# A change to a kernel

A Trainium2 kernel in raw Bass. Each change is traced through the code before it is run; then its result is given, and at the end why.

## The inputs

From the reference program:

~~~python
D_MODEL = 2048
BATCH = 1
SEQ = 256
DEPTH = 1
A_HEADS = 16
A_KV_HEADS = 4
A_HEAD_DIM = 64
A_GROUP = A_HEADS // A_KV_HEADS
WINDOW = 128
A_BLOCK = 128
A_Q_WIDTH = A_HEADS * A_HEAD_DIM
A_KV_WIDTH = A_KV_HEADS * A_HEAD_DIM
N_BUCKETS = 32
MAX_DISTANCE = 128
B_HEADS = 4
B_KEY_DIM = 128
B_VAL_DIM = 256
B_QK_WIDTH = B_HEADS * B_KEY_DIM
B_V_WIDTH = B_HEADS * B_VAL_DIM
B_GATE_RANK = 16
B_GATE_TAU = 16.0
B_CHUNK = 64
D_FF = -(-(8 * D_MODEL) // (3 * 256)) * 256
EPS = 1e-6
NEG_INF = -1e30
IN_SPLITS = (A_Q_WIDTH, A_KV_WIDTH, A_KV_WIDTH,
             B_QK_WIDTH, B_QK_WIDTH, B_V_WIDTH, B_GATE_RANK, B_V_WIDTH,
             D_MODEL, D_MODEL)
IN_WIDTH = sum(IN_SPLITS)
CHUNK = 64
Q_BLOCK = 128
CONV_WIDTH = 1024
CONV_K = 3
MLA_HEADS = 16
Q_LORA = 512
KV_LORA = 512
QK_NOPE = 128
QK_ROPE = 64
V_HEAD = 128
MLA_WIDTH = MLA_HEADS * V_HEAD
ROPE_THETA = 10000.0
MEM_TOKENS = 256
MEM_HEADS = 4
MEM_HEAD_DIM = 256
MEM_WIDTH = MEM_HEADS * MEM_HEAD_DIM
def setup_inputs(seed=0):
    out = dict(first_inputs(seed))
    for name, value in second_inputs(seed + 1).items():
        if name != "x":
            out[name + "_2"] = value
    return out
def setup_inputs(seed=0):
    import zlib
    import numpy as np
    out = dict(_drawn_inputs(seed))
    spreads = {}
    factors = {'norm_mix_g': 3.198,
     'sinks': 20.586,
     'b_gate': 3.283,
     'gla_norm_g': 7.158,
     'norm_ffn_g': 3.615,
     'norm_g_2': 4.453,
     'mla_q_norm_g_2': 39.067,
     'mla_kv_norm_g_2': 45.684,
     'mla_qn_nope_g_2': 40.134,
     'mla_qn_rope_g_2': 56.894,
     'mla_kn_nope_g_2': 42.416,
     'mla_kn_rope_g_2': 60.505,
     'mem_norm_g_2': 36.856,
     'mem_qn_g_2': 38.818,
     'mem_kn_g_2': 44.351}
    for name, (base, spread) in spreads.items():
        noise = np.random.default_rng([zlib.crc32(name.encode()), seed]).standard_normal(out[name].shape)
        drawn = base * np.exp(spread * noise) if base else spread * noise
        out[name] = __import__('jax').numpy.asarray(drawn.astype(out[name].dtype))
    for name, factor in factors.items():
        out[name] = (out[name] * factor).astype(out[name].dtype)
    return out
~~~

## The kernel

This version passes the check below. Parts that the changes do not touch are left out, as marked.

~~~python
from contextlib import ExitStack, contextmanager
import numpy as np
import concourse.bass as bass
from concourse import mybir
ALU = mybir.AluOpType
ACT = mybir.ActivationFunctionType
AX = mybir.AxisListType
F32 = mybir.dt.float32
F32R = mybir.dt.float32r
I32 = mybir.dt.int32
P = 128
S = 256
T = S // P
D = 2048
KT = D // P
CW = 512
NEG = -1e30
EPS = 1e-6
AH, AKV, AD = 16, 4, 64
# ... lines 20 to 23 left out
FF = 5632
# ... lines 25 to 35 left out
MH, DN, DR, DV = 16, 128, 64, 128
EH, ED = 4, 256
C2 = {}
# ... lines 39 to 41 left out
    C2[_n] = _o
# ... lines 43 to 49 left out
GCOL = {}
_o = 0
for _n, _w in GAINS:
    GCOL[_n] = _o
# ... lines 54 to 57 left out
BIASW = 384
BCOPY = 16
def shape_constants():
# ... lines 61 to 71 left out
    at, cols, o = {}, [], 0
    for name, a in parts.items():
        a = np.asarray(a, np.float32)
        at[name] = (o, a.shape[1])
# ... lines 76 to 92 left out
    def at(self, k=0):
        v = self.n + k
        return v if self.i is None else v + self.i * self.stride
    def next(self, by=1):
        self.n += by
        return self.at()
# ... lines 99 to 108 left out
        for c, by in counts.items():
            c.i, c.stride = i, by
        yield i
        for c, by in counts.items():
            assert c.n - starts[c] == by, (c.n - starts[c], by)
    for c, by in counts.items():
        c.i, c.stride, c.n = None, 0, starts[c] + n * by
def need(eng, sem, value):
    if isinstance(value, int) and value <= 0:
        return
    eng.wait_ge(sem, value)
class Chunk:
    def __init__(self, name, x, x0, kts, per, w, weight, col, step=0):
        self.name, self.x, self.x0, self.kts, self.per, self.w = name, x, x0, kts, per, w
        self.stacked = name in STACKED
# ... lines 124 to 130 stand in the diff
    def pairs(name, x, x0, kts, weight, col, n=D // CW):
        return (name, n // 2, [Chunk(name, x, x0, kts, 2, CW, weight, col + k * CW, 2 * CW) for k in range(2)])
    out = []
    out += [one("qa", "A", 0, KT, "w_in", C1["qa"]), one("qa", "A", 0, KT, "w_in", C1["qa"] + CW)]
    out += [one("kva", "A", 0, KT, "w_in", C1["ka"])]
    out += [one("qb", "A", 0, KT, "w_in", C1["qb"]), one("kb", "A", 0, KT, "w_in", C1["kb"])]
    out += [one("vb", "A", 0, KT, "w_in", C1["vb"] + k * CW) for k in range(2)]
    out += [one("ob", "A", 0, KT, "w_in", C1["ob"] + k * CW) for k in range(2)]
    out += [one("glow", "A", 0, KT, "w_in", C1["glow"], w=RANK, per=16)]
    for ks in ((0, 1, 2), (3,)):
        out += [one("gate_a", "A", 0, KT, "w_in", C1["ga"] + k * CW) for k in ks]
# ... lines 142 to 180 left out
def build(nc, ap, out, scratch):
    SEG = segments()
    ALL = [(c, k) for _, n, cs in SEG for k in range(n) for c in cs]
    with ExitStack() as ctx:
        def sb(name, shape, dt=F32):
            return ctx.enter_context(nc.sbuf_tensor(name, shape, dt))
        def sem(name):
            return ctx.enter_context(nc.semaphore(name))
# ... lines 189 to 194 left out
        xres = sb("xres", [P, T, D])
        stage = sb("stage", [P, 4, CW])
        work = sb("work", [P, 2048])
        etmp = sb("etmp", [P, T, CW])
# ... lines 199 to 210 left out
        def area(kb, nkb):
            return arena[:, int(kb * 256):int((kb + nkb) * 256)]
# ... lines 213 to 239 left out
        ff_rows = area(0, 44).rearrange("p (i q m) -> p i q m", i=FF // CW, q=4)
        mem_squares = area(44, 4).rearrange("p (t b n) -> p t b n", t=T, b=4)
        mem_rows = area(48, 4).rearrange("p (t q n) -> p t q n", t=T, q=4)
        mem_turn = area(48, 4).rearrange("p (a k c) -> p k a c", k=4, c=32)
        xres_squares = [area(8 * k, 4).rearrange("p (t b n) -> p t b n", t=T, b=4) for k in range(3)]
        xres_rows = [area(8 * k + 4, 4).rearrange("p (t q n) -> p t q n", t=T, q=4) for k in range(3)]
        xres_turn = [area(8 * k + 4, 4).rearrange("p (a k c) -> p k a c", k=4, c=32) for k in range(3)]
        squares = stage[:].rearrange("p (z h) (b t n) -> p z (h b) t n", z=2, b=2, t=T)
# ... lines 248 to 252 left out
        cgt = area(0, 4).rearrange("p (t n) -> p t n", t=T)
        bgt = area(4, 4).rearrange("p (t n) -> p t n", t=T)
        vT = arena[:, 8 * 256:8 * 256 + 4 * (S + 2)].rearrange("p (k s) -> p k s", k=4)
# ... lines 256 to 264 stand in the diff
        total_rows = area(16, 16).rearrange("p (k q m) -> p k q m", k=4, q=4)
        total_turn = area(16, 16).rearrange("p (j q t k c) -> p j t k q c", j=4, q=4, t=T, k=4)
        side3 = area(0, 16).rearrange("p (k t n) -> p k t n", k=4, t=T)
# ... lines 268 to 294 left out
        def cols(x, k):
            return x[:, k] if len(x.shape) == 4 else x[:, :, k * CW:(k + 1) * CW]
        acc = [ctx.enter_context(nc.psum_tensor(f"acc{i}", [P, T, 512], F32)) for i in range(2)]
        bankt = ctx.enter_context(nc.psum_tensor("banks", [P, 4, 512], F32))
        landed = [sem(f"landed{i}") for i in range(RAW)]
        hi_done, lo_done = sem("hi_done"), sem("lo_done")
        w_used = sem("w_used")
        acc_free = [sem("acc_free0"), sem("acc_free1")]
        unit_src, unit_done, unit_free = sem("unit_src"), sem("unit_done"), sem("unit_free")
        act_req, act_done = sem("act_req"), sem("act_done")
        step = sem("step")
        astep = sem("astep")
        x_first = [sem(f"x_first{k}") for k in range(2)]
        x_in = [sem(f"x_in{k}") for k in range(4)]
        c_in, g_in, small_in = sem("c_in"), sem("g_in"), sem("small_in")
        ident_in, first_gain_in = sem("ident_in"), sem("first_gain_in")
        b_in, b_row, b_ready = sem("b_in"), sem("b_row"), sem("b_ready")
        gla_in, mem_in, fin_in = sem("gla_in"), sem("mem_in"), sem("fin_in")
        squares_done = sem("squares_done")
        x_split, ff_split, part_done = sem("x_split"), sem("ff_split"), sem("part_done")
# ... lines 315 to 326 stand in the diff
            w = ap[c.weight]
            col = c.col if c.step == 0 else c.col + i * c.step
            v = w.rearrange("(k p) n -> p k n", p=P)[:, g * c.per:(g + 1) * c.per, :]
            return v[:, :, bass.ds(col, c.w)]
        @block.sync
        def _(sp):
            def x_quarter(k):
                sp.dma_start(cols(xres, k), cols(ap["x"].rearrange("(t p) n -> p t n", p=P), k)).then_inc(x_in[k], 16)
            def constants():
                sp.dma_start(cst[:, P:], ap["const"][:, P:]).then_inc(c_in, 16)
                o = 0
                for nm, rows in GAINS[1:]:
                    sp.dma_start(grow[o:o + rows, :], ap[nm].rearrange("(r p) -> r p", p=P)).then_inc(g_in, 16)
                    o += rows
                sp.dma_start(onehot, ap["onehot"]).then_inc(b_in, 16)
                sp.dma_start(rel_b, ap["rel_bias"]).then_inc(b_in, 16)
                sp.dma_start(bmask, ap["bias_mask"]).then_inc(b_in, 16)
                sp.dma_start(sinks[:], ap["sinks"].rearrange("(a n) -> a n", a=1).to_broadcast([P, AH])).then_inc(small_in, 16)
                sp.dma_start(rope_g[:, 0, :], ap["mla_qn_rope_g_2"].rearrange("(a n) -> a n", a=1).to_broadcast([P, DR])).then_inc(small_in, 16)
                sp.dma_start(rope_g[:, 1, :], ap["mla_kn_rope_g_2"].rearrange("(a n) -> a n", a=1).to_broadcast([P, DR])).then_inc(small_in, 16)
                for t in range(T):
                    sp.dma_start(posi[:, t:t + 1], ap["positions_2"].rearrange("(t p a) -> t p a", p=P, a=1)[t]).then_inc(small_in, 16)
# ... lines 349 to 399 stand in the diff
                def granule(dst_size, src, shape):
                    need(sp, lo_done, G.at(1 - RAW))
                    s = G.slot(RAW)
                    dst = raw[:, s, 0:dst_size].rearrange("p (k n) -> p k n", k=shape)
                    sp.dma_start(dst, src).then_inc(landed[s], 16)
# ... lines 405 to 409 left out
                    if G.i is None and G.n == RAW:
                        constants()
                def body(i):
# ... lines 413 to 458 stand in the diff
                else:
                    with engine_loop(sp, n, {G: sum(c.grans for c in chunks)}) as i:
                        body(i)
                if name == "kva":
                    sp.wait_ge(b_ready, 16)
                    for q in range(0, P, BCOPY):
                        shifted = bass.AP(scratch.tensor, P - 1 - q, [[BIASW, BCOPY], [P * (BIASW + 1), AH], [1, 2 * P]])
                        sp.dma_start(bias_t[q:q + BCOPY], shifted).then_inc(b_ready, 16)
            for k in range(3):
                sp.wait_ge(out_ready, k + 1)
                sp.dma_start(out.rearrange("(t p) n -> p t n", p=P)[:, :, k * CW:(k + 1) * CW],
                             xres[:, :, k * CW:(k + 1) * CW]).then_inc(stored, 16)
            for t in range(T):
# ... lines 472 to 477 stand in the diff
            mm = pe.matmul
            def granule(c, g, bank, first_k=0, last_k=None):
                pe.wait_ge(lo_done, G.at(1))
# ... lines 481 to 544 left out
            def activations():
                XS.n += 1
                pe.wait_ge(x_split, XS.n)
# ... lines 548 to 866 left out
            def mla_pair(ks, uq, ukv, *others, turn=False):
# ... lines 868 to 889 left out
                for h, t, o in both:
                    rows = slice(h * DR, (h + 1) * DR)
# ... lines 892 to 942 left out
        class Walk:
# ... lines 944 to 965 left out
            def some(self, n):
                self.ahead(min(n, self.head(self.next - 1, None) - self.part))
# ... lines 968 to 1006 left out
        def _(act):
# ... lines 1008 to 1012 left out
            A = Count()
# ... lines 1014 to 1047 left out
            def high_turned(dst, turned, kt):
                for t in range(T):
                    ins = act.activation(XH[dst][:, kt:kt + 4, t * P:(t + 1) * P].rearrange("p k (q c) -> p k q c", q=4),
                                         turned[:, t], ACT.Copy)
                ins.then_inc(act_done, 1)
                W.R.next()
# ... lines 1054 to 1074 left out
            def plain(n=1):
                for _ in range(n):
                    W.split_next()
                    done_chunk()
# ... lines 1079 to 1087 left out
            def softmax(heads, width, x=work):
                for h in range(heads):
                    act.wait_ge(act_req, W.R.at(1))
                    w, o = width(h)
                    act.activation(x[:, o:o + w], x[:, o:o + w], ACT.Exp, bias=sm[:, 16 + h:17 + h],
                                          accum_out=sm[:, 24 + h:25 + h]).then_inc(act_done, 1)
# ... lines 1094 to 1133 left out
            for g in range(AKV):
                for b in range(T):
# ... lines 1136 to 1139 left out
                    act.wait_ge(act_req, W.R.at(1))
                    act.activation(sm[:, 32:36], sm[:, 28:32], ACT.Exp).then_inc(act_done, 1)
# ... lines 1142 to 1153 left out
                    act.wait_ge(act_req, W.R.at(1))
                    act.activation(XH["B"][:, 2 * g:2 * g + 2, b * P:(b + 1) * P],
                                   W.bank()[:, 0:S].rearrange("p (k s) -> p k s", k=2), ACT.Copy).then_inc(act_done, 1)
# ... lines 1157 to 1159 left out
            for t in range(T):
                act.wait_ge(act_req, W.R.at(1 + t))
                act.activation(gtmp[:, t, :], gtmp[:, t, :], ACT.Exp, scale=-1.0).then_inc(astep, 1)
            for t in range(T):
                act.wait_ge(astep, A.next())
                act.activation(gtmp[:, t, :], gtmp[:, t, :], ACT.Ln, bias=1.0).then_inc(act_done, 1)
                W.R.next()
            skip_units(T)
            for t in range(T):
                W.back(2)
                act.wait_ge(unit_done, W.U.at(1))
                act.wait_ge(act_req, W.R.at(1))
                act.activation(gtmp[:, 0, :], W.bank(), ACT.Exp, scale=1.0 / TAU)
                act.activation(gtmp[:, 1, :], W.bank(), ACT.Exp, scale=-1.0 / TAU).then_inc(act_done, 1)
# ... lines 1174 to 1176 left out
                act.wait_ge(act_req, W.R.at(1))
                act.activation(gtmp[:, 0, :], W.bank(), ACT.Exp, scale=1.0 / TAU).then_inc(act_done, 1)
# ... lines 1179 to 1184 left out
            act.wait_ge(act_req, W.R.at(1))
            act.activation(dec[:, 0:16], W.bank()[:, 0:16], ACT.Exp, scale=1.0 / TAU).then_inc(act_done, 1)
            W.R.next()
            skip_units(1)
            for h in range(BH):
# ... lines 1190 to 1193 left out
                act.activation(etmp[:, 0, :], W.bank(), ACT.Square).then_inc(squares_done, 1)
# ... lines 1195 to 1197 left out
                split_unit("B", 8 + 2 * h)
            W.back_end()
            gated(cols(merged1, 3))
            plain()
            gated(*(cols(side1, k) for k in range(4)))
# ... lines 1203 to 1219 stand in the diff
                gated()
# ... lines 1221 to 1227 stand in the diff
                                             scale=gcol[:, g:g + 1])
                    ins.then_inc(act_done, 1)
                    W.R.next()
            n = FF // CW
            ffn_pass()
            W.some(1)
            act.wait_ge(act_req, W.R.at(1))
            act.activation(cs[:].rearrange("p t c n -> p (t c n)"), cs[:].rearrange("p t c n -> p (t c n)"), ACT.Sin).then_inc(act_done, 1)
# ... lines 1236 to 1240 left out
            plain()
            skip_units(2)
            plain()
            skip_units(2)
            plain()
            def hidden_split(j):
                act.wait_ge(act_req, W.R.at(1))
                if j == FG + 4:
# ... lines 1249 to 1255 stand in the diff
                ins.then_inc(act_done, 1)
                W.R.next()
            hidden_split(0)
            plain()
# ... lines 1260 to 1284 left out
            for h2 in range(2):
# ... lines 1286 to 1292 left out
                for hh in range(2):
# ... lines 1294 to 1301 left out
                    act.wait_ge(act_req, W.R.at(1))
# ... lines 1303 to 1306 left out
                    ins.then_inc(act_done, 1)
# ... lines 1308 to 1315 left out
            def conv_split(h):
                for p in range(2):
                    act.wait_ge(act_req, W.R.at(1))
                    kt = 4 * h + 2 * p
                    act.activation(XH["B"][:, kt:kt + 2, :].rearrange("p k s -> p (k s)"), cvT[h][:, p * 512:(p + 1) * 512],
                                   ACT.Copy).then_inc(act_done, 1)
# ... lines 1322 to 1397 left out
                    mla_pair(i, pr)
            for k in range(4):
                gated(cols(side3, k))
# ... lines 1401 to 1416 stand in the diff
        @block.vector
        def _(dve):
            W = Walk(dve)
            V = Count()
            XS = Count()
            SRC, REQ, SQ = Count(), Count(), Count()
# ... lines 1423 to 1435 left out
            def tell(sem_):
                dve.sem_inc(sem_, 1)
# ... lines 1438 to 1456 left out
            def row_rstd(x, w):
                nq = w // CW
                for t in range(T):
                    for q in range(nq):
                        v = x[:, t, q * CW:(q + 1) * CW]
                        ttr(etmp[:, q % 2, :], v, v, sm[:, 4 + t * nq + q:5 + t * nq + q]).then_inc(step, 1)
# ... lines 1463 to 1472 left out
            def row_part(x, k):
                for t in range(T):
                    v = x[:, t, k * CW:(k + 1) * CW]
                    ins = ttr(etmp[:, t, :], v, v, sm[:, 4 + 4 * t + k:5 + 4 * t + k])
                ins.then_inc(step, 1)
                dve.wait_ge(step, V.next())
# ... lines 1479 to 1493 left out
            def ask_high():
                dve.sem_inc(act_req, 1)
                REQ.n += 1
            def low_part(dst, kt, gain=None, asked=False):
                if not asked:
                    ask_high()
                dve.wait_ge(unit_done, W.U.at(1))
                b = W.bank()
                dve.wait_ge(act_done, W.R.next())
                hi, lo = XH[dst], XL[dst]
                if gain is None:
                    TT(lo[:, kt:kt + 2, :].rearrange("p k s -> p (k s)"), b,
                            hi[:, kt:kt + 2, :].rearrange("p k s -> p (k s)").bitcast(F32), ALU.subtract).then_inc(unit_free, 1)
                    dve.wait_ge(unit_free, W.U.next())
                else:
                    for k in range(2):
                        ins = STT(lo[:, kt + k, :], b[:, k * S:(k + 1) * S], gcol[:, gain + k:gain + k + 1],
                                  hi[:, kt + k, :].bitcast(F32), ALU.mult, ALU.subtract)
                    ins.then_inc(unit_free, 1)
                    dve.wait_ge(unit_free, W.U.next())
            def norm_split(dst, kt0, kts, gain, x, w, back=(), scaled=False, meanwhile=None):
                if not scaled:
                    row_rstd(x, w)
                def fill(p, s):
# ... lines 1518 to 1521 left out
                    dve.wait_ge(unit_src, SRC.next())
                turn_and_split(dst, kt0, kts, gain, fill, back)
            def turned_quarter(dst, k, gain=None, meanwhile=None):
                for p in range(2):
                    dve.sem_inc(unit_src, 1)
                    SRC.n += 1
                    ask_high()
                W.some(1)
                if meanwhile:
                    meanwhile()
                for p in range(2):
                    kt = 4 * k + 2 * p
                    low_part(dst, kt, None if gain is None else gain + kt, asked=True)
                activations()
            def product_and_turn(dst, total, side):
                for k in range(4):
                    take_add_times(cols(total, k), cols(side, k))
                    turned_quarter(dst, k)
            def turn_blocks(squares_, src):
                for t in range(T):
                    ins = dve.transpose(squares_[:, :, t].rearrange("p b (k c) -> p b k c", c=32),
                                        src[:, t, :].rearrange("p (k b c) -> p b k c", k=4, c=32))
                return ins
            def low_turned(dst, turned, kt):
                for t in range(T):
                    lo, hi = (x[dst][:, kt:kt + 4, t * P:(t + 1) * P].rearrange("p k (q c) -> p k q c", q=4) for x in (XL, XH))
# ... lines 1548 to 1553 stand in the diff
                dve.wait_ge(w_used, W.E.next(c.grans))
                a = acc[W.C.slot(2)]
                W.C.next()
                dve.sem_inc(act_req, 1)
                REQ.n += 1
                dve.wait_ge(act_done, W.R.next())
# ... lines 1560 to 1578 left out
            def take_silu(dst, c=None):
# ... lines 1580 to 1584 left out
                STT(dst, etmp[:], 1.0, a[:], ALU.add, ALU.mult).then_inc(acc_free[W.C.slot(2, -1)], 1)
# ... lines 1586 to 1604 left out
            def take_add(dst):
                W.split_next()
                dve.wait_ge(w_used, W.E.next(this().grans))
                a = acc[W.C.slot(2)]
                W.C.next()
                STT(dst, a[:], 0.5, dst, ALU.mult, ALU.add).then_inc(acc_free[W.C.slot(2, -1)], 1)
                dve.wait_ge(acc_free[W.C.slot(2, -1)], W.C.rounds(2, 1))
            def take(c):
# ... lines 1613 to 1619 left out
                if c.name in GATED:
                    dve.sem_inc(act_req, 1)
                    REQ.n += 1
                    dve.wait_ge(act_done, W.R.next())
                    STT(into, etmp[:], 1.0, a[:], ALU.add, ALU.mult).then_inc(acc_free[W.C.slot(2, -1)], 1)
# ... lines 1625 to 1643 left out
            dve.sem_inc(unit_src, 1 + KT // 2)
# ... lines 1645 to 1649 left out
            dve.sem_inc(act_req, KT // 2)
# ... lines 1651 to 1658 left out
            dve.sem_inc(unit_src, 2)
# ... lines 1660 to 1734 left out
            for g in range(AKV):
                for b in range(T):
# ... lines 1737 to 1768 left out
                    for u in range(b + 1):
                        n = 4 // (b + 1)
                        some = sc[:, u * n:(u + 1) * n, :]
# ... lines 1772 to 1801 left out
            for t in range(T):
# ... lines 1803 to 1810 left out
                dve.sem_inc(act_req, 1)
                REQ.n += 1
            for t in range(T):
                dve.wait_ge(act_done, W.R.next())
                TT(loga[:, t, :], loga[:, t, :], gtmp[:, t, :], ALU.subtract).then_inc(step, 1)
                dve.wait_ge(step, V.next())
                if t == 0:
                    dve.sem_inc(unit_src, 2)
                    SRC.n += 2
            for t in range(T):
                if t:
                    dve.sem_inc(unit_src, 2)
# ... lines 1823 to 1825 left out
                dve.sem_inc(act_req, 1)
                REQ.n += 1
                dve.wait_ge(act_done, W.R.next())
# ... lines 1829 to 1834 left out
                dve.sem_inc(act_req, 1)
                REQ.n += 1
                dve.wait_ge(act_done, W.R.next())
                TT(kb[:, t, :], kb[:, t, :], gtmp[:, 0, :], ALU.mult).then_inc(unit_free, 1)
                dve.wait_ge(unit_free, W.U.next())
                dve.sem_inc(unit_src, 1)
                SRC.n += 1
                dve.sem_inc(unit_src, 1)
# ... lines 1843 to 1848 left out
            dve.sem_inc(unit_src, 1)
# ... lines 1850 to 1852 left out
            dve.sem_inc(act_req, 1)
            REQ.n += 1
            dve.wait_ge(act_done, W.R.next())
# ... lines 1856 to 1862 left out
            for h in range(BH):
                if h == 0:
                    dve.sem_inc(unit_src, 3)
# ... lines 1866 to 1881 left out
                dve.sem_inc(unit_src, 1)
# ... lines 1883 to 1885 left out
                dve.tensor_reduce(sm[:, 0:2], etmp[:, 0, :].rearrange("p (t n) -> p t n", t=T), AX.X, ALU.add).then_inc(step, 1)
# ... lines 1887 to 1896 left out
                dve.sem_inc(unit_src, more)
                SRC.n += more
                if h == BH - 1:
                    ask_high()
                    W.ahead(2)
                low_part("B", 8 + 2 * h, asked=(h == BH - 1))
            activations()
            W.back_end()
            take_sigmoid()
            take_times(cols(merged1, 3))
            for k in range(4):
# ... lines 1908 to 1916 stand in the diff
                        g = GCOL["norm_ffn_g"] + j
                        ins = STT(lo, xres_turn[k - 1][:, j % 4], gcol[:, g:g + 1], hi.bitcast(F32), ALU.mult, ALU.subtract)
# ... lines 1919 to 1932 stand in the diff
            TT(r_square, sm[:, 2:4], r_half, ALU.mult).then_inc(step, 1)
            dve.wait_ge(step, V.next())
# ... lines 1935 to 1941 stand in the diff
                ins.then_inc(hid_turned, 1)
                dve.wait_ge(hid_turned, i + 1)
            def ffn_pass(i, mem=None):
                if mem is not None:
                    for t in range(T):
                        ins = dve.transpose(mem_squares[:, t].rearrange("p b (k c) -> p b k c", c=32),
                                            memx[:, t, mem * CW:(mem + 1) * CW].rearrange("p (k b c) -> p b k c", k=4, c=32))
                    ins.then_inc(mem_turned, 1)
                    dve.wait_ge(mem_turned, mem + 1)
# ... lines 1951 to 1962 left out
                if mem is not None:
                    dve.wait_ge(act_done, W.R.next())
# ... lines 1965 to 2005 left out
            ins.then_inc(act_req, 1)
            dve.wait_ge(act_req, REQ.next())
# ... lines 2008 to 2028 left out
            def turn_keys(j):
                for hh in range(2):
                    dve.wait_ge(unit_done, W.U.at(1))
                    b = W.bank()
                    for k in range(2):
                        g = GCOL["mem_kn_g_2"] + k
                        ins = TS(memkT[:, (2 * j + hh + 2) % EH, k, :], b[:, k * S:(k + 1) * S], gcol[:, g:g + 1], None, ALU.mult)
                    ins.then_inc(unit_free, 1)
                    dve.wait_ge(unit_free, W.U.next())
            kx = work[:, 0:1024].rearrange("p (t n) -> p t n", t=T)
# ... lines 2039 to 2045 stand in the diff
                    s = stage[:, W.U.slot(4, hh), :].rearrange("p (t n) -> p t n", t=T)
                    TS(s[:, 0, :], kx[:, 0, hh * ED:(hh + 1) * ED], sm[:, 4 + hh:5 + hh], None, ALU.mult)
                    TS(s[:, 1, :], kx[:, 1, hh * ED:(hh + 1) * ED], sm[:, 6 + hh:7 + hh], None, ALU.mult).then_inc(unit_src, 1)
                    dve.wait_ge(unit_src, SRC.next())
# ... lines 2050 to 2054 left out
            take_scaled(cols(memv, 0), r_mem_half)
            def hidden_split(j, meanwhile=None):
# ... lines 2057 to 2061 left out
                dve.wait_ge(act_done, W.R.next())
# ... lines 2063 to 2069 left out
            def square_parts(k):
                g = fin_g[:, k * CW:(k + 1) * CW]
                for t in range(T):
                    v = xres[:, t, k * CW:(k + 1) * CW]
                    ttr(etmp[:, 0, :], v, v, sm[:, 4 + 4 * t + k:5 + 4 * t + k])
                    TT(etmp[:, 1, :], v, g, ALU.mult).then_inc(step, 1)
                    dve.wait_ge(step, V.next())
                    ttr(etmp[:, 0, :], etmp[:, 1, :], etmp[:, 1, :], sm[:, 12 + 4 * t + k:13 + 4 * t + k]).then_inc(step, 1)
# ... lines 2078 to 2091 left out
            for p in range(4):
                dve.sem_inc(unit_src, 1)
# ... lines 2094 to 2106 left out
            def add_part(k):
                a = acc[W.C.slot(2)]
                W.C.next()
                TT(cols(xres, k), a[:], cols(xres, k), ALU.add).then_inc(acc_free[W.C.slot(2, -1)], 1)
                dve.wait_ge(acc_free[W.C.slot(2, -1)], W.C.rounds(2, 1))
                for p in range(2):
                    dve.sem_inc(unit_src, 1)
# ... lines 2114 to 2362 left out
            dve.sem_inc(unit_src, 1)
# ... lines 2364 to 2378 left out
            def mla_pair(i, pr, uq, ukv, *others):
# ... lines 2380 to 2392 left out
                if (i, pr) == (0, 1):
                    dve.sem_inc(unit_src, 2)
# ... lines 2395 to 2406 left out
                for u, (x, n, o) in enumerate(((q4[:, :, :, 0:DN], DN, 12), (kx, DN, 20), (rotated, DR, 16))):
# ... lines 2408 to 2411 left out
                    dve.wait_ge(unit_src, SRC.next(3 if last else 1))
# ... lines 2413 to 2424 left out
                dve.wait_ge(unit_src, SRC.at())
# ... lines 2426 to 2446 left out
            for k in range(4):
                if k < 2:
                    for j in (2 * k, 2 * k + 1):
                        turn_blocks(silz_squares[j % 2], cols(silz, j)).then_inc(silz_turned, 1)
                        dve.wait_ge(silz_turned, j + 1)
                take_sigmoid()
                if k < 2:
                    for j in (2 * k, 2 * k + 1):
                        ask_high()
                        dve.wait_ge(act_done, W.R.next())
                        low_turned("B", silz_turn[:, j], 4 * j)
# ... lines 2458 to 2476 stand in the diff
            W.split_next()
            a = acc[W.C.slot(2)]
            for t in range(T):
                dve.wait_ge(part_done, 2 + t)
                v = xres[:, t, 3 * CW:]
                STT(v, a[:, t, :], 0.5, v, ALU.mult, ALU.add).then_inc(out_ready, 1)
_FLAT = ("norm_mix_g", "sinks", "b_gate", "gla_norm_g", "norm_ffn_g", "norm_final_g", "norm_g_2", "conv_w_2",
         "mla_q_norm_g_2", "mla_kv_norm_g_2", "mla_qn_nope_g_2", "mla_qn_rope_g_2", "mla_kn_nope_g_2", "mla_kn_rope_g_2",
         "mem_norm_g_2", "mem_qn_g_2", "mem_kn_g_2", "positions_2")
def kernel(**inputs):
# ... lines 2487 to 2498 left out
    scratch = nc.dram_tensor("bias_rows", (AH, P * (BIASW + 1)), F32, kind="Internal").ap()
# ... lines 2500 to 2502 left out
~~~

## The check

Each version is built for the chip and then run in the instruction-level simulator with its race detector on. The run must end, and the outputs must be finite and agree with the reference within bounds. A version can fail by a data race, a semaphore race, a deadlock, NaN or inf, wrong values, a read of memory that it has not written, or a refusal by the build. The simulator fills memory that was never written with NaN and refuses most reads of bytes that still belong to an earlier tile.

## Change 1, to the kernel above

~~~diff
--- before.py
+++ after.py
@@ -124,7 +124,6 @@
         self.weight, self.col, self.step = weight, col, step
         self.grans = kts // per
 STACKED = ("glow", "kr")
-BLOCK = T * CW
 def segments():
     def one(name, x, x0, kts, weight, col, w=CW, per=2):
         return (name, 1, [Chunk(name, x, x0, kts, per, w, weight, col)])
@@ -256,9 +255,8 @@
         cvT = work[:, 0:1024], area(40, 4)
         merged2 = area(16, 16).rearrange("p (k t n) -> p k t n", k=4, t=T)
         silz = area(32, 16).rearrange("p (k t n) -> p k t n", k=4, t=T)
-        side2_flat = area(48, 4)
-        side2 = side2_flat.rearrange("p (t n) -> p t n", t=T)
-        silz_squares = [x.rearrange("p (b t n) -> p b t n", b=4, t=T) for x in (side2_flat, etmp[:].rearrange("p t n -> p (t n)"))]
+        side2 = area(48, 4).rearrange("p (t n) -> p t n", t=T)
+        silz_squares = [x.rearrange("p (b t n) -> p b t n", b=4, t=T) for x in (area(48, 4), etmp[:].rearrange("p t n -> p (t n)"))]
         silz_rows = area(32, 16).rearrange("p (k q m) -> p k q m", k=4, q=4)
         silz_turn = area(32, 16).rearrange("p (j q t k c) -> p j t k q c", j=4, q=4, t=T, k=4)
         total_squares = [area(32 + 4 * k, 4).rearrange("p (b t n) -> p b t n", b=4, t=T) for k in range(3)]
@@ -315,12 +313,10 @@
         scored = sem("scored")
         stored = sem("stored")
         hid_turned, mem_turned, mem_moved = sem("hid_turned"), sem("mem_turned"), sem("mem_moved")
-        hid_written, mem_written = sem("hid_written"), sem("mem_written")
-        xres_turned, xres_written, xres_moved = sem("xres_turned"), sem("xres_written"), sem("xres_moved")
-        silz_turned, silz_written = sem("silz_turned"), [sem(f"silz_written{k}") for k in range(2)]
-        silz_moved = [sem(f"silz_moved{k}") for k in range(2)]
-        total_turned, total_written, total_moved = sem("total_turned"), sem("total_written"), sem("total_moved")
         hid_moved = [sem("hid_moved0"), sem("hid_moved1")]
+        xres_turned, xres_moved = sem("xres_turned"), sem("xres_moved")
+        silz_turned, silz_moved = sem("silz_turned"), [sem(f"silz_moved{k}") for k in range(2)]
+        total_turned, total_moved = sem("total_turned"), sem("total_moved")
         out_ready = sem("out_ready")
         block = ctx.enter_context(nc.Block())
         def weight_src(c, g, i):
@@ -349,51 +345,6 @@
             def x_eighth(k):
                 o = slice(k * CW // 2, (k + 1) * CW // 2)
                 sp.dma_start(xres[:, :, o], ap["x"].rearrange("(t p) n -> p t n", p=P)[:, :, o]).then_inc(x_first[k], 16)
-            def put_blocks(region, src, written):
-                sp.dma_start(bass.AP(scratch.tensor, region * P * BLOCK, [[BLOCK, P], [1, BLOCK]]),
-                             src).then_inc(written, 16)
-            def get_blocks(region, dst, bs, moved):
-                for b in bs:
-                    rows = bass.AP(scratch.tensor, region * P * BLOCK + b * (BLOCK // 4), [[BLOCK, 32], [32 * BLOCK, 4], [1, BLOCK // 4]])
-                    sp.dma_start(dst[32 * b:32 * b + 32], rows).then_inc(moved, 16)
-            def put_hidden(i):
-                sp.wait_ge(hid_turned, i + 1)
-                put_blocks(i % 2, squares[:, i % 2].rearrange("p b t n -> p (b t n)"), hid_written)
-            def get_hidden(i, bs):
-                if bs[0] == 0:
-                    sp.wait_ge(hid_written, 16 * (i + 1))
-                get_blocks(i % 2, ff_rows[:, i], bs, hid_moved[i % 2])
-            def put_mem(k):
-                sp.wait_ge(mem_turned, k + 1)
-                put_blocks(2, mem_squares.rearrange("p t b n -> p (t b n)"), mem_written)
-            def get_mem(k, bs):
-                if bs[0] == 0:
-                    sp.wait_ge(mem_written, 16 * (k + 1))
-                for b in bs:
-                    rows = bass.AP(scratch.tensor, 2 * P * BLOCK + b * P, [[BLOCK, 32], [CW, T], [32 * BLOCK, 4], [1, P]])
-                    sp.dma_start(mem_rows[32 * b:32 * b + 32], rows).then_inc(mem_moved, 16)
-            def put_xres(k):
-                sp.wait_ge(xres_turned, k + 1)
-                put_blocks(k % 2, xres_squares[k].rearrange("p t b n -> p (t b n)"), xres_written)
-            def get_xres(k, bs):
-                if bs[0] == 0:
-                    sp.wait_ge(xres_written, 16 * (k + 1))
-                for b in bs:
-                    rows = bass.AP(scratch.tensor, (k % 2) * P * BLOCK + b * P, [[BLOCK, 32], [CW, T], [32 * BLOCK, 4], [1, P]])
-                    sp.dma_start(xres_rows[k][32 * b:32 * b + 32], rows).then_inc(xres_moved, 16)
-            def put_silz(j):
-                sp.wait_ge(silz_turned, j + 1)
-                put_blocks(j % 2, silz_squares[j % 2].rearrange("p b t n -> p (b t n)"), silz_written[j % 2])
-            def get_silz(j):
-                sp.wait_ge(silz_written[j % 2], 16 * (j // 2 + 1))
-                get_blocks(j % 2, silz_rows[:, j], range(4), silz_moved[j % 2])
-            def put_total(k):
-                sp.wait_ge(total_turned, k + 1)
-                put_blocks(k % 2, total_squares[k].rearrange("p b t n -> p (b t n)"), total_written)
-            def get_total(k, bs):
-                if bs[0] == 0:
-                    sp.wait_ge(total_written, 16 * (k + 1))
-                get_blocks(k % 2, total_rows[:, k], bs, total_moved)
             x_eighth(0)
             G = Count()
             for name, n, chunks in SEG:
@@ -413,46 +364,6 @@
                     for c in chunks:
                         for g in range(c.grans):
                             granule(c.per * c.w, weight_src(c, g, i), c.per)
-                            at = c.col // CW
-                            if (c.name == "w_out" and at >= 2) or (c.name == "ffn_gate" and i == 0):
-                                k = at - 2 if c.name == "w_out" else 2
-                                if g == 5:
-                                    put_xres(k)
-                                elif g > 5:
-                                    get_xres(k, (2 * g - 12, 2 * g - 11))
-                            if (c.name == "mla_out" and at >= 2) or (c.name == "w_o" and at == 0):
-                                k = at - 2 if c.name == "mla_out" else 2
-                                if g == 5:
-                                    put_total(k)
-                                elif g > 5:
-                                    get_total(k, (2 * g - 12, 2 * g - 11))
-                            if c.name == "gm":
-                                gm = (c.col - C2["gm"]) // CW
-                                if (gm, g) == (1, 5):
-                                    put_silz(0)
-                                    put_silz(1)
-                                elif (gm, g) == (1, 6):
-                                    get_silz(0)
-                                elif (gm, g) == (1, 7):
-                                    get_silz(1)
-                                elif (gm, g) == (2, 6):
-                                    put_silz(2)
-                                    put_silz(3)
-                                elif (gm, g) == (2, 7):
-                                    get_silz(2)
-                                elif (gm, g) == (3, 0):
-                                    get_silz(3)
-                            if c.name == "ffn_gate" and 2 <= i < 6:
-                                if g == 0:
-                                    put_mem(i - 2)
-                                elif g < 3:
-                                    get_mem(i - 2, (2 * g - 2, 2 * g - 1))
-                            if (c.name == "ffn_up" and i > 0) or (c.name == "mem_k" and c.col):
-                                done = i - 1 if c.name == "ffn_up" else FF // CW - 1
-                                if g == 5:
-                                    put_hidden(done)
-                                elif g > 5:
-                                    get_hidden(done, (2 * g - 12, 2 * g - 11))
                 if n <= 2 or name == "ffn_up":
                     for i in range(n):
                         body(i)
@@ -472,6 +383,34 @@
                 sp.wait_ge(out_ready, 4 + t)
                 sp.dma_start(out[t * P:(t + 1) * P, 3 * CW:], xres[:, t, 3 * CW:]).then_inc(stored, 16)
             sp.wait_ge(stored, 16 * 5)
+        @block.gpsimd
+        def _(pool):
+            def move(rows, squares_, moved):
+                for b in range(4):
+                    for q in range(4):
+                        pool.dma_start(rows[32 * b:32 * b + 32, q, :],
+                                       squares_[32 * q:32 * q + 32, b].rearrange("p t n -> p (t n)")).then_inc(moved, 16)
+            for k in range(3):
+                pool.wait_ge(xres_turned, k + 1)
+                for b in range(4):
+                    for q in range(4):
+                        pool.dma_start(xres_rows[k][32 * b:32 * b + 32, :, q, :],
+                                       xres_squares[k][32 * q:32 * q + 32, :, b, :]).then_inc(xres_moved, 16)
+            for i in range(FF // CW):
+                if 1 <= i < 5:
+                    pool.wait_ge(mem_turned, i)
+                    for b in range(4):
+                        for q in range(4):
+                            pool.dma_start(mem_rows[32 * b:32 * b + 32, :, q, :],
+                                           mem_squares[32 * q:32 * q + 32, :, b, :]).then_inc(mem_moved, 16)
+                pool.wait_ge(hid_turned, i + 1)
+                move(ff_rows[:, i], squares[:, i % 2], hid_moved[i % 2])
+            for j in range(4):
+                pool.wait_ge(silz_turned, j + 1)
+                move(silz_rows[:, j], silz_squares[j % 2], silz_moved[j % 2])
+            for k in range(3):
+                pool.wait_ge(total_turned, k + 1)
+                move(total_rows[:, k], total_squares[k], total_moved)
         @block.tensor
         def _(pe):
             G, C, U, XS = Count(), Count(), Count(), Count()
@@ -1203,17 +1142,16 @@
             product_and_turn("A")
             act.dma_start(memx, ap["mem_2"].rearrange("(t p) n -> p t n", p=P)).then_inc(mem_in, 16)
             for k in range(4):
+                plain()
+                W.some(1)
                 if k:
-                    W.some(3)
                     act.wait_ge(act_req, W.R.at(1))
-                    act.wait_ge(xres_moved, 64 * k)
+                    act.wait_ge(xres_moved, 256 * k)
                     for j in range(4 * k - 4, 4 * k):
                         ins = act.activation(XH["B"][:, j, :].rearrange("p (a c) -> p a c", c=32), xres_turn[k - 1][:, j % 4], ACT.Copy,
                                              scale=gcol[:, GCOL["norm_ffn_g"] + j:GCOL["norm_ffn_g"] + j + 1])
                     ins.then_inc(act_done, 1)
                     W.R.next()
-                plain()
-                W.some(1)
             for kt in (12, 14):
                 split_unit("B", kt, GCOL["norm_ffn_g"] + kt)
             def ffn_pass(mem=None):
@@ -1221,7 +1159,7 @@
                 plain()
                 if mem is not None:
                     act.wait_ge(act_req, W.R.at(1))
-                    act.wait_ge(mem_moved, 64 * (mem + 1))
+                    act.wait_ge(mem_moved, 256 * (mem + 1))
                     for k in range(4):
                         g = GCOL["mem_norm_g_2"] + 4 * mem + k
                         ins = act.activation(XH["A"][:, 4 * mem + k, :].rearrange("p (a c) -> p a c", c=32), mem_turn[:, k], ACT.Copy,
@@ -1249,7 +1187,7 @@
                     act.dma_start(fin_g, ap["norm_final_g"].rearrange("(a n) -> a n", a=1).to_broadcast([P, D])).then_inc(fin_in, 16)
                 if j == 0:
                     for z in range(2):
-                        act.wait_ge(hid_moved[z], 64 * ((n + 1 - z) // 2))
+                        act.wait_ge(hid_moved[z], 256 * ((n + 1 - z) // 2))
                 b = 4 * (j % 2)
                 for k in range(4):
                     ins = act.activation(XH["B"][:, b + k, :].rearrange("p (t q c) -> p t q c", t=T, c=32), ffT[:, j % FG, k], ACT.Copy)
@@ -1401,16 +1339,15 @@
                 if k < 2:
                     for j in (2 * k, 2 * k + 1):
                         act.wait_ge(act_req, W.R.at(1))
-                        act.wait_ge(silz_moved[j % 2], 64 * (k + 1))
+                        act.wait_ge(silz_moved[j % 2], 256 * (k + 1))
                         high_turned("B", silz_turn[:, j], 4 * j)
             for k in range(4):
-                if k:
-                    W.some(3)
-                    act.wait_ge(act_req, W.R.at(1))
-                    act.wait_ge(total_moved, 64 * k)
-                    high_turned("A", total_turn[:, k - 1], 4 * k - 4)
                 plain()
                 W.some(1)
+                if k:
+                    act.wait_ge(act_req, W.R.at(1))
+                    act.wait_ge(total_moved, 256 * k)
+                    high_turned("A", total_turn[:, k - 1], 4 * k - 4)
             for kt in (12, 14):
                 split_unit("A", kt)
             plain(4)
@@ -1548,6 +1485,10 @@
                     ins = TT(lo, turned[:, t], hi.bitcast(F32), ALU.subtract)
                 ins.then_inc(step, 1)
                 dve.wait_ge(step, V.next())
+            def ask_quarter():
+                for p in range(2):
+                    dve.sem_inc(unit_src, 1)
+                    SRC.n += 1
             def activations():
                 tell(x_split)
             def ask_tanh(c):
@@ -1908,9 +1849,20 @@
                 take_sigmoid()
             product_and_turn("A", merged1, side1)
             for k in range(4):
+                take_add(cols(xres, k))
+                if k < 3:
+                    turn_blocks(xres_squares[k].rearrange("p t b n -> p b t n"), cols(xres, k)).then_inc(xres_turned, 1)
+                    dve.wait_ge(xres_turned, k + 1)
+                else:
+                    ask_quarter()
                 if k:
-                    W.some(3)
                     ask_high()
+                if k == 3:
+                    ask_high()
+                    ask_high()
+                W.some(1)
+                row_part(xres, k)
+                if k:
                     dve.wait_ge(act_done, W.R.next())
                     for j in range(4 * k - 4, 4 * k):
                         lo, hi = (x["B"][:, j, :].rearrange("p (a c) -> p a c", c=32) for x in (XL, XH))
@@ -1919,14 +1871,9 @@
                     ins.then_inc(step, 1)
                     dve.wait_ge(step, V.next())
                     activations()
-                take_add(cols(xres, k))
-                if k < 3:
-                    turn_blocks(xres_squares[k].rearrange("p t b n -> p b t n"), cols(xres, k)).then_inc(xres_turned, 1)
-                    dve.wait_ge(xres_turned, k + 1)
-                    W.some(1)
-                    row_part(xres, k)
-                else:
-                    turned_quarter("B", 3, GCOL["norm_ffn_g"], meanwhile=lambda: row_part(xres, 3))
+            for kt in (12, 14):
+                low_part("B", kt, GCOL["norm_ffn_g"] + kt, asked=True)
+            activations()
             row_end()
             TS(r_half, sm[:, 2:4], 0.5, None, ALU.mult).then_inc(step, 1)
             dve.wait_ge(step, V.next())
@@ -1935,7 +1882,7 @@
             hid = work[:, 0:1024].rearrange("p (t n) -> p t n", t=T)
             gate_c, up_c = next(cc for nm, _, cc in SEG if nm == "ffn_up")
             def turn_hidden(i):
-                need(dve, hid_moved[i % 2], 64 * (i // 2))
+                need(dve, hid_moved[i % 2], 256 * (i // 2))
                 for t in range(T):
                     ins = dve.transpose(squares[:, i % 2, :, t].rearrange("p b (k c) -> p b k c", c=32),
                                         hid[:, t, :].rearrange("p (k b c) -> p b k c", k=4, c=32))
@@ -2039,7 +1986,7 @@
             def stage_keys(j):
                 if j == 0:
                     for z in range(2):
-                        dve.wait_ge(hid_moved[z], 64 * ((n + 1 - z) // 2))
+                        dve.wait_ge(hid_moved[z], 256 * ((n + 1 - z) // 2))
                 head_norms(kx, 2, ED, ED)
                 rsqrt(4, ED)
                 for hh in range(2):
@@ -2458,19 +2405,25 @@
                 if k == 1:
                     activations()
             for k in range(4):
-                if k:
-                    W.some(3)
-                    ask_high()
-                    dve.wait_ge(act_done, W.R.next())
-                    low_turned("A", total_turn[:, k - 1], 4 * k - 4)
-                    activations()
                 take_add_times(cols(merged2, k), cols(side3, k))
                 if k < 3:
                     turn_blocks(total_squares[k], cols(merged2, k)).then_inc(total_turned, 1)
                     dve.wait_ge(total_turned, k + 1)
-                    W.some(1)
                 else:
-                    turned_quarter("A", 3)
+                    ask_quarter()
+                if k:
+                    ask_high()
+                if k == 3:
+                    ask_high()
+                    ask_high()
+                W.some(1)
+                if k:
+                    dve.wait_ge(act_done, W.R.next())
+                    low_turned("A", total_turn[:, k - 1], 4 * k - 4)
+                    activations()
+            for kt in (12, 14):
+                low_part("A", kt, asked=True)
+            activations()
             for k in range(3):
                 take_add(cols(xres, k))
                 tell(out_ready)
~~~

### Trace

1. Hunks in order.
- `BLOCK` is dropped.
- `side2_flat` is folded back into `side2` and `silz_squares` (same bytes, `area(48, 4)`).
- The `*_written` semaphores are dropped; `xres_moved`, `mem_moved` and `total_moved` stay single, while `hid_moved` and `silz_moved` stay split by parity.
- The SP put/get helpers and their calls are removed.
- A new gpsimd block issues direct SBUF-to-SBUF DMAs, 16 per 128x1024 block.
- ACT: the xres and total splits move after `plain()` and `W.some(1)`, and thresholds go from 64 to 256 per block.
- DVE: `ask_quarter` is added; the xres and total loops turn quarter k before splitting quarter k-1; the tail is unrolled; hid thresholds become 256.

2. Shapes of `move`. `squares[:, z]` is [P, 4, 2, 128], and `(t n)` is contiguous with 256 elements. The source `squares_[32q:32q+32, b]` is [32, 256] and the destination `rows[32b:32b+32, q, :]` is [32, 256]. The old path wrote partition 32q+p at offset b*256 and read it back into partition 32b+p, slot q. The two mappings are the same. Partitions lie in dim 0 on both sides, and both sides are SBUF, so a DMA may touch them.

3. Shapes for xres and mem. The source `[32q.., :, b, :]` is [32, 2, 128], and the destination `[32b.., :, q, :]` is [32, 2, 128]. The old pattern `[[BLOCK,32],[CW,T],[32*BLOCK,4],[1,P]]` starting at b*P gives the same element for each (t, q, n). This agrees.

4. Counts. Each block is 4*4 DMAs of 16, so 256. For hid there are 11 blocks: z=0 gets 6 and z=1 gets 5, and `(n + 1 - z) // 2` gives 12//2=6 and 11//2=5. For silz, parity 0 gets j=0,2 and the thresholds are 256 and 512. These match.

5. Could the new pool order deadlock? After three xres blocks, pool iteration i=1 waits `mem_turned` 1, then `hid_turned` 2. The old SP code put mem 0 in gate pass 2 and hidden 1 in up pass 2. In DVE's `ffn_pass` the mem transpose stands at the top. If hidden 1 is turned before mem 0, pool only delays its move; the need for it comes at `turn_hidden(3)`, a later pass. The exact call places are left out, but neither visible order makes a cycle. Iterations 5 to 10 wait only on hid. silz and total follow in DVE's order.

6. Do requests match in the new xres loop? At k=1 and k=2 DVE asks once and ACT serves once. At k=3 DVE asks three times; ACT serves one turned quarter and then `split_unit` for 12 and 14, three in all. `ask_quarter` gives two `unit_src` increments, as `turned_quarter` did. `activations()` runs three times in the loop and once after it, four in all, as before. `W.some(3)` goes on both engines together, and the remaining splits fall to `split_next`. Balanced; the total loop counts the same way.

7. Are the source blocks reused too soon? `xres_squares[k]` and `xres_rows[k]` are distinct for k=0..2 (areas 0-4, 4-8, 8-12, and so on). `total_squares` are distinct as well. The DVE writes are therefore not in conflict with pool reads of an earlier k.

8. Now the wait on `xres_moved`, trip by trip. Old order at k=1: DVE did `ask_high()` and waited `act_done`, which ACT gave only after `xres_moved >= 64`, and only then turned quarter 1. Block 1 could not be moving while block 0's count was awaited. New order:
- k=0: take_add, turn 0, `xres_turned`=1. Pool issues 16 DMAs, which add 256 in all.
- k=1: take_add, turn 1, `xres_turned`=2. Only afterwards does DVE call `ask_high()`, and ACT meets `act.wait_ge(xres_moved, 256 * k)` with 256.

9. Does anything hold pool back between the two blocks? Its loop is `pool.wait_ge(xres_turned, k + 1)` followed by 16 `dma_start`s. It has no explicit wait for `xres_moved`. Once `xres_turned` is 2 it issues block 1's DMAs on the same semaphore, with block 0 possibly in flight.

10. Could same-queue order save it? The Trainium skill's DMA page says that DMAs on one engine or queue are not ordered in completion, that nothing orders them across the 16 engines, and that two DMAs in flight sharing one semaphore can meet an earlier threshold with the later one's partial increments. Here value 256 can be made of, say, 255 from block 0 and 1 from block 1. ACT would then read `xres_turn[0]` while a piece of `xres_rows[0]` has not landed.

11. Could another chain order block 0's completion before block 1's issue? DVE's take_add(1) waits for `w_used` and acc semaphores, driven by weights and matmuls. No printed line there waits on `xres_moved`. `row_part(xres, 0)` uses `step` only. ACT's first such wait is the one at k=1, and its request follows `xres_turned`=2. Nothing closes this.

12. The k=2 trip has the same shape: threshold 512, with block 2 already released by `xres_turned`=3. At k=3 the threshold is 768, the final total, so that one is sound.

13. The other moved semaphores. hid: `need(dve, hid_moved[i % 2], 256 * (i // 2))` stands before the turn of i, so each parity has one block in flight. silz: blocks 0 and 1 use different semaphores, and blocks 2 and 3 are turned only after DVE's `act_done` of trip k=0, which follows both `silz_moved` waits. mem: DVE waits `act_done` in the pass, after ACT's `mem_moved` wait, before the next mem turn. All sound.

14. total: `turn_blocks(total_squares[k], ...)` raises `total_turned` to k+1 before `ask_high()`, and ACT then waits `256 * k` on the single `total_moved`. This repeats steps 8 to 10 at k=1 and k=2.

15. Ranking. Shapes, counts and balance hold, and no cycle appears. The first flaw met is the wait at 256 on `xres_moved`, which increments of two concurrent DMA groups can meet. It is structural and independent of simulated timing, so a race detector is expected to report a semaphore race there. The read of `xres_rows[0]` that it leaves unordered is the consequence. Numbers would probably still come out right on a typical schedule, since block 0 would normally finish long before. The forecast is a semaphore race at the xres moves, with `total_moved` as a second instance.

Verdict before the run: it fails with a semaphore race (chance of passing: 14 in 100).

### Result

The version failed with a semaphore race.

~~~text
SemaphoreRace: Activation (I-15694) waits for semaphore $149 xres_moved >= 256, which can be met by Pool (I-1826) (incremented it to 16), Pool (I-1827) (incremented it to 32), Pool (I-1828) (incremented it to 48), Pool (I-1829) (incremented it to 64), Pool (I-1830) (incremented it to 80), Pool (I-1831) (incremented it to 96), Pool (I-1832) (incremented it to 112), Pool (I-1833) (incremented it to 128), Pool (I-1834) (incremented it to 144), Pool (I-1835) (incremented it to 160), Pool (I-1836) (incremented it to 176), Pool (I-1837) (incremented it to 192), Pool (I-1838) (incremented it to 208), Pool (I-1839) (incremented it to 224), Pool (I-1840) (incremented it to 240), Pool (I-1841) (incremented it to 256) and also by Pool (I-1826) (incremented it to 16), Pool (I-1827) (incremented it to 32), Pool (I-1828) (incremented it to 48), Pool (I-1829) (incremented it to 64), Pool (I-1830) (incr
~~~

## Trying a fix

Steps 8 to 10 found this fault: I-1826 to I-1841 are block 0's 16 moves, which reach 256. The message then repeats them and is cut at I-1830; a mix with block 1 likely follows. Step 14's `total_moved` is mended too, both by parity like `silz_moved`.

~~~diff
--- before.py
+++ after.py
@@ -315,7 +315,7 @@
         hid_turned, mem_turned, mem_moved = sem("hid_turned"), sem("mem_turned"), sem("mem_moved")
         hid_moved = [sem("hid_moved0"), sem("hid_moved1")]
-        xres_turned, xres_moved = sem("xres_turned"), sem("xres_moved")
+        xres_turned, xres_moved = sem("xres_turned"), [sem(f"xres_moved{k}") for k in range(2)]
         silz_turned, silz_moved = sem("silz_turned"), [sem(f"silz_moved{k}") for k in range(2)]
-        total_turned, total_moved = sem("total_turned"), sem("total_moved")
+        total_turned, total_moved = sem("total_turned"), [sem(f"total_moved{k}") for k in range(2)]
         out_ready = sem("out_ready")
         block = ctx.enter_context(nc.Block())
@@ -396,5 +396,5 @@
                     for q in range(4):
                         pool.dma_start(xres_rows[k][32 * b:32 * b + 32, :, q, :],
-                                       xres_squares[k][32 * q:32 * q + 32, :, b, :]).then_inc(xres_moved, 16)
+                                       xres_squares[k][32 * q:32 * q + 32, :, b, :]).then_inc(xres_moved[k % 2], 16)
             for i in range(FF // CW):
                 if 1 <= i < 5:
@@ -411,5 +411,5 @@
             for k in range(3):
                 pool.wait_ge(total_turned, k + 1)
-                move(total_rows[:, k], total_squares[k], total_moved)
+                move(total_rows[:, k], total_squares[k], total_moved[k % 2])
         @block.tensor
         def _(pe):
@@ -1147,5 +1147,5 @@
                 if k:
                     act.wait_ge(act_req, W.R.at(1))
-                    act.wait_ge(xres_moved, 256 * k)
+                    act.wait_ge(xres_moved[(k - 1) % 2], 256 * ((k + 1) // 2))
                     for j in range(4 * k - 4, 4 * k):
                         ins = act.activation(XH["B"][:, j, :].rearrange("p (a c) -> p a c", c=32), xres_turn[k - 1][:, j % 4], ACT.Copy,
@@ -1347,5 +1347,5 @@
                 if k:
                     act.wait_ge(act_req, W.R.at(1))
-                    act.wait_ge(total_moved, 256 * k)
+                    act.wait_ge(total_moved[(k - 1) % 2], 256 * ((k + 1) // 2))
                     high_turned("A", total_turn[:, k - 1], 4 * k - 4)
             for kt in (12, 14):
~~~

The waits become 256 on parity 0, 256 on parity 1, then 512 on parity 0. Block 2 is released only after DVE's `act_done` of k=1, which follows the wait for block 0, so one block per semaphore is in flight. Two semaphores are added where the change dropped six. The remaining risk is a fault that the first one hid, in the reordered splits or in left-out TensorE lines; none shows in the printed lines. Chance of passing: 83 in 100.

The patched version passed the check.

The run confirms that the patched version has no race left that the check can see; it was not run on a chip. The patch cures the fault: the counts of blocks in flight together are now apart, and Pool may still start block k before block k-1 has landed. It gives up no overlap and no part of the change, only two more semaphores. The `total_moved` hunks were not tested alone.

## Why change 1 failed

The rule is on the Trainium skill's DMA page: a count shared by DMAs in flight can pass before the earlier one has landed, and one queue does not order completions. A chip could be harmed too: ACT may read `xres_turn[0]` with part of block 0 missing (not run). In the earlier kernel DVE waited for `act_done` on block k-1 before turning block k, so only one block was in flight.

The trace in hindsight. The forecast was right, and by the reported cause. Steps 8 to 10 decided it, and they hold. Recounted: 4 × 4 × 16 = 256; hid blocks 6 and 5; silz 256 and 512; requests 1, 1, 3 for k=1 to 3. The message is cut before it names a move of block 1, but the race report and the pass with the counts kept apart together bear out step 11, that no other chain orders block 0's completion before block 1's moves. Steps 5 and 11 leaned partly on left-out lines, the body of `ffn_pass` and the weight-driven waits; the pass of the patched version bears out step 5, that Pool's order makes no deadlock. No run reported the `total_moved` instance of step 14, which rests on the code alone.

To carry over. When a loop is reordered so that block k is released before the consumer has waited for block k-1, check whether both blocks' DMAs increment one semaphore. If they do, and nothing else orders block k's increments after those of block k-1, an intermediate threshold does not prove that block k-1 has landed. With alternating semaphores, the increments of a reuse must be ordered after the consumer's wait for the earlier use, or after the increments which that wait counted.
